# A change to a kernel

A Trainium2 kernel in Tile. Each change is traced through the code before it is run; then its result is given, and at the end why.

## The inputs

From the reference program:

~~~python
D_MODEL = 1024
BATCH = 1
SEQ = 1024
DEPTH = 2
CTX_LEN = 256
GRID_W = 64
N_MIXERS = 3
MIXER_POOL = 0
MIXER_ATTN = 1
MIXER_RET = 2
POOL_WINDOWS = (2, 4, 8, 16)
POOL_GROUP = D_MODEL // 4
ATTN_HEADS = 8
ATTN_KV_HEADS = 2
ATTN_HEAD_DIM = D_MODEL // ATTN_HEADS
ATTN_GROUP = ATTN_HEADS // ATTN_KV_HEADS
Q_BLOCK = 128
ROPE_THETA = 10000.0
RET_HEADS = 4
RET_DK = D_MODEL // RET_HEADS
RET_DV = 2 * D_MODEL // RET_HEADS
RET_CHUNK = 128
D_FF = 2816
CONV_WIDTH = 3
EPS = 1e-6
kernel_name = 'hybrid_pool_gqa_retention_convffn_dit'
_drawn_inputs = setup_inputs
def setup_inputs(seed: int = 0) -> dict:
    key = jax.random.key(seed)
    ks = jax.random.split(key, 22)
    n_pool, n_attn, n_ret = _layer_counts()
    d = D_MODEL
    def nrm(k, shape):
        return jax.random.normal(k, shape, jnp.float32)
    def w(k, shape, fan_in, gain=1.0):
        return nrm(k, shape) * (gain * fan_in ** -0.5)
    def ones_noise(k, shape):
        return 1.0 + 0.05 * nrm(k, shape)
    decay_base = jnp.asarray(np.log(2.0 ** (5 + np.arange(RET_HEADS)) - 1.0).astype(np.float32))
    return {
        'x': nrm(ks[0], (BATCH, SEQ, d)),
        'c': nrm(ks[1], (BATCH, d)),
        'ctx': nrm(ks[2], (BATCH, CTX_LEN, d)),
        'c_ctx': nrm(ks[3], (d,)),
        'ada_w': w(ks[4], (DEPTH, d, 6 * d), d, 0.5),
        'ada_b': 0.01 * nrm(ks[5], (DEPTH, 6 * d)),
        'norm_w': ones_noise(ks[6], (DEPTH, 2, d)),
        'pool_w': w(ks[7], (n_pool, 4, POOL_GROUP, POOL_GROUP), POOL_GROUP),
        'pool_b': 0.01 * nrm(ks[8], (n_pool, d)),
        'pool_scale': ones_noise(ks[9], (n_pool, d)),
        'attn_w_qkv': w(ks[10], (n_attn, d, (ATTN_HEADS + 2 * ATTN_KV_HEADS) * ATTN_HEAD_DIM), d),
        'attn_q_gain': ones_noise(ks[11], (n_attn, ATTN_HEAD_DIM)),
        'attn_k_gain': ones_noise(ks[12], (n_attn, ATTN_HEAD_DIM)),
        'attn_w_o': w(ks[13], (n_attn, ATTN_HEADS * ATTN_HEAD_DIM, d), ATTN_HEADS * ATTN_HEAD_DIM),
        'ret_w_in': w(ks[14], (n_ret, d, 2 * RET_HEADS * RET_DK + 2 * RET_HEADS * RET_DV), d),
        'ret_decay_logit': decay_base[None, None, :] + 0.1 * nrm(ks[15], (n_ret, 2, RET_HEADS)),
        'ret_gn_w': ones_noise(ks[16], (n_ret, RET_HEADS * RET_DV)),
        'ret_w_out': w(ks[17], (n_ret, RET_HEADS * RET_DV, d), RET_HEADS * RET_DV),
        'ffn_w_up': w(ks[18], (DEPTH, d, 2 * D_FF), d),
        'ffn_conv_w': w(ks[19], (DEPTH, CONV_WIDTH, 2 * D_FF), CONV_WIDTH),
        'ffn_conv_b': 0.01 * nrm(ks[20], (DEPTH, 2 * D_FF)),
        'ffn_w_down': w(ks[21], (DEPTH, D_FF, d), D_FF),
    }
def setup_inputs(seed=0):
    import zlib
    import numpy as np
    out = dict(_drawn_inputs(seed))
    spreads = {}
    factors = {'ctx': 8.0,
     'c_ctx': 3.441,
     'ada_b': 3.839,
     'pool_b': 8.0,
     'pool_scale': 3.914,
     'attn_q_gain': 8.0,
     'attn_k_gain': 8.0,
     'ffn_conv_b': 8.0}
    for name, (base, spread) in spreads.items():
        noise = np.random.default_rng([zlib.crc32(name.encode()), seed]).standard_normal(out[name].shape)
        drawn = base * np.exp(spread * noise) if base else spread * noise
        out[name] = __import__('jax').numpy.asarray(drawn.astype(out[name].dtype))
    for name, factor in factors.items():
        out[name] = (out[name] * factor).astype(out[name].dtype)
    return out
~~~

## The kernel

This version passes the check below. Parts that the changes do not touch are left out, as marked.

~~~python
from contextlib import ExitStack
import numpy as np
import concourse.bass as bass
import concourse.tile as tile
from concourse import mybir
from concourse.masks import make_identity
from concourse._compat import with_exitstack
F32 = mybir.dt.float32
F32R = mybir.dt.float32r
AF = mybir.ActivationFunctionType
ALU = mybir.AluOpType
AX = mybir.AxisListType
# ... lines 13 to 17 left out
LAT = 1024
CTX = 256
TOK = LAT + CTX
NT = TOK // P
NLT = LAT // P
# ... lines 23 to 25 left out
KVH = 2
HD = 128
# ... lines 28 to 33 left out
TM = 176
# ... lines 35 to 47 left out
def _band_table():
# ... lines 49 to 51 left out
    for g, w in enumerate(WINDOWS):
# ... lines 53 to 64 left out
def backbone(ctx: ExitStack, tc: tile.TileContext, io, out: bass.AP):
# ... lines 66 to 113 left out
    tm_lat, tm_ctx = at(TM, NLT, D), at(TM + 4 * NLT, NT - NLT, D)
    def tm(i, *cut):
        v = tm_lat[:, i] if i < NLT else tm_ctx[:, i - NLT]
        return v[:, cut[0] : cut[1]] if cut else v
    def tm_pair(i):
        return tm_lat[:, i : i + 2] if i < NLT else tm_ctx
# ... lines 120 to 125 left out
    def split(hi, lo, src, lo_eng=None):
        nc.scalar.copy(hi, src)
        (lo_eng or nc.gpsimd).tensor_tensor(out=lo, in0=src, in1=hi.bitcast(F32), op=ALU.subtract)
# ... lines 129 to 152 left out
    scaled = [at(112 + 2.125 * (3 + i), BAND) for i in range(NT)]
# ... lines 154 to 163 left out
    for i in range(NT):
        src = x_in[i * P : (i + 1) * P] if i < NLT else ctx_in[(i - NLT) * P : (i - NLT + 1) * P]
        nc.sync.dma_start(tm(i), src)
# ... lines 167 to 208 left out
    def rows_in(src, a, b):
        pt, n = one(), b - a
        nc.tensor.transpose(pt[:, 0:n], src[0:n], ident[0:n, 0:n])
# ... lines 212 to 224 left out
    def to_row(src, n, r, ps, stg):
        nc.tensor.transpose(ps[0 : n * KT, 0:P], src, ident)
# ... lines 227 to 257 left out
    ss, mm_, rs, tt_ = (st[:, q, 0:NT] for q in range(4))
# ... lines 259 to 266 left out
    def make_bands():
        o = 0
        for v in (1, 2):
            eng = nc.vector if v == 1 else nc.gpsimd
            eng.tensor_copy(bands[v], bands[0])
            for g, w in enumerate(WINDOWS):
# ... lines 273 to 277 left out
    def scale_band(i):
        v = 1 if i in (0, NLT) else 2 if i in (NLT - 1, NT - 1) else 0
        nc.vector.tensor_scalar(out=scaled[i], in0=bands[v], scalar1=rs[:, i : i + 1], scalar2=1.0,
                                op0=ALU.mult, op1=ALU.mult)
    def window(kt, o, n):
# ... lines 283 to 294 left out
        for q, (i, a, b, sh) in enumerate(parts):
# ... lines 296 to 298 left out
        split(hi, lo, ps[:, 0:n], nc.vector)
# ... lines 300 to 317 left out
    def mix(i):
        s = int(i >= NLT)
# ... lines 320 to 326 left out
    def mix_out(i, eng):
        y = ys()
        nc.vector.tensor_tensor(out=y, in0=mixps.pop(i), in1=mixrow[int(i >= NLT)], op=ALU.mult)
        eng.tensor_tensor(out=tm(i), in0=tm(i), in1=y, op=ALU.add)
    zs = at(152, KT, 32)
    def shift_a():
        nc.gpsimd.memset(zs, 0.0)
        for s in range(2):
            sh = mod[:, 0, 0, s]
            for g, w in enumerate(WINDOWS):
# ... lines 337 to 352 left out
    def add_bias(i, eng):
        eng.tensor_tensor(out=tm(i), in0=tm(i), in1=brow[int(i >= NLT)], op=ALU.add)
# ... lines 355 to 377 left out
    for i in range(NT):
# ... lines 379 to 381 left out
    on(20.5, lambda: rstd_of(5, NT))
    for i in range(NT):
# ... lines 384 to 391 left out
    for q, u in enumerate(units0[:5]):
# ... lines 393 to 409 left out
    for n, i in enumerate((0, 1, 8, 9, 2, 3, 4, 5, 6, 7)):
# ... lines 411 to 414 left out
    for n, i in enumerate((8, 9, 0, 1, 2, 3, 4, 5, 6, 7)):
# ... lines 416 to 433 left out
        acts = sorted(acts, key=lambda a: a[0])
# ... lines 435 to 460 left out
    place = {(j, op): slots[4 * j + n] for j in range(2) for n, op in enumerate(PLAIN)}
    place.update({(j, op): slots[(8 * (j - 1) + n) % 12] for j in range(2, NJ) for n, op in enumerate(OPS)})
# ... lines 463 to 472 left out
    def w0_make(j, op):
# ... lines 474 to 477 left out
        src = {"a11": a11, "a12": a12, "a21": a21, "a22": a22, "s1": sfa, "s2": sfb, "s3": sfa, "s4": sfb}[op]
# ... lines 479 to 485 left out
        split(*place[j, op], src)
# ... lines 487 to 514 left out
    def conv_ops(l, j, half, dst, src, n):
        cv, f = conv[l], half * NJ + j
        def ident():
            nc.scalar.activation(dst, src, AF.Identity, scale=cv[:, 1, f : f + 1], bias=cv[:, 3, f : f + 1])
        def tap(t):
            d = t - 1
            lo, hi = max(0, -d), min(n, n - d)
            nc.vector.scalar_tensor_tensor(out=dst[:, lo:hi], in0=src[:, lo + d : hi + d], scalar=cv[:, t, f : f + 1],
# ... lines 523 to 614 left out
    def put(items, j=None, p=None, every=0, also=()):
        also = list(also)
        t0 = span(pe)
        for n, item in enumerate(items):
# ... lines 619 to 652 left out
    acts = [(1, lambda: rstd_of(4, NLT))] + [(2, lambda i=i: norm2(i, i > 5)) for i in range(4, NLT)]
    acts += [(t_man, lambda: ctx.enter_context(tc.manual_schedule()))]
    acts += [(t_lat + 0.01 * q, lambda q=q: t0_subs(q)) for q in range(HK)]
    acts += [(t_lat + 2 + n, lambda m=m: t0_hi(m)) for n, m in enumerate((1, 0, 2, 3))]
    acts += [(t_lat + 6 + n, lambda m=m: t0_lo(m)) for n, m in enumerate((1, 0, 2, 3))]
    for j, t in ((0, end0), (1, end1)):
        acts += ctx_acts(j, end[j, "Gb"], end[j, "Vb"]) + lat_acts(j, t - 0.7 + 1.3 * j, t - 0.7, t + 4 + 6 * j, 3.8 + 4.5 * j)
    acts += [(t_raw + 0.1 * n, lambda op=op: w0_make(1, op)) for n, op in enumerate(PLAIN)]
    t_made = 0
    for j in range(2, NJ):
        if j < last:
            acts.append((max(t_made, use[j, "a11"][0] - 9) + 0.01, lambda j=j: w0_load(j + 1)))
        for n, op in enumerate(OPS):
# ... lines 666 to 697 left out
    def d0_split(n):
        if n < len(seq0):
            w, u = dw_raw.pop(n), dg_raw.pop(n)
            ws, gs = wd0(), tuple(x[:, 0 : u.shape[1]] for x in g0_sp())
            split(*gs, u, nc.vector)
            split(*ws, w)
# ... lines 704 to 721 left out
    def d0_out(i, half):
        c = half * 512
        v = tm(i, c, c + 512)
        nc.vector.tensor_tensor(out=v, in0=bank(BANKS0[i][half]), in1=g2rows[int(i >= NLT)][:, c : c + 512], op=ALU.mult)
# ... lines 726 to 755 left out
    def ada_reduce(u):
# ... lines 757 to 760 left out
        def add_up():
            ps = small()[:, 0:256]
            for s, acc in enumerate(av):
# ... lines 764 to 788 left out
    vlat, vc = at(TM + 32, NLT, KVH * HD), at(156, NT - NLT, KVH * HD)
# ... lines 790 to 796 left out
    def wq_split(cg, q, eng=None):
        hi, lo = (w[:, 2 * q : 2 * q + 2] for w in wq[cg])
        split(hi, lo, wraws.pop((cg, q)), eng)
    def stream(i):
        return int(i >= NLT)
# ... lines 802 to 820 left out
    def turn_tile(i, l, sub, xh, f, hi, lo, banks, on_act=False):
        for hf in range(2):
            turn_half(i, l, sub, hf, xh, f, banks(), on_act)
        split(hi, lo, f.rearrange("p (k t) -> p k t", k=KT))
    def prep_a(i):
        if i < NLT:
# ... lines 827 to 832 left out
    def prep_b(i, hf, pt, on_act=False):
        turn_half(i, 1, 0, hf, xh_, xf_, pt, on_act)
        if hf:
            split(*h1s[i % 2], xf_.rearrange("p (k t) -> p k t", k=KT), None if i else nc.vector)
# ... lines 837 to 839 left out
    def project(i, cg, bank_=None):
# ... lines 841 to 848 left out
        def evac():
            if cg < 2:
                nc.scalar.copy(qk[:, 4 * cg : 4 * cg + 4].rearrange("p h d -> p (h d)"), ps[0])
            else:
                nc.scalar.copy(qk[:, HEADS:NH].rearrange("p h d -> p (h d)"), ps[0][:, 0:256])
                nc.scalar.copy(vlat[:, i] if i < NLT else vc[:, i - NLT], ps[0][:, 256:512])
        return [(T3, lambda k=k: mm(k)) for k in range(KT)] + [(0, evac)]
    def shape_qk(i, which, part):
        lat = i < NLT
        h0, h1 = (0, HEADS) if which == "q" else (HEADS, NH)
        nh = h1 - h0
        qk = qks[i % 2]
        qv, tmp = qk[:, h0:h1], (qtmp7 if i == NLT - 1 and which == "q" else qtmp)[:, h0:h1]
        h_ = hs[:, :, 2 * (i % 2) + (which == "q"), 0:nh]
        if part == 0:
            nc.scalar.activation(tmp, qv, AF.Square)
            nc.vector.tensor_reduce(out=h_[:, 0], in_=tmp, axis=AX.X, op=ALU.add)
            rstd_a(h_[:, 0], HD, h_[:, 2])
            return
        if part == 1:
            rstd_b(h_[:, 0], HD, *(h_[:, q] for q in range(1, 4)))
            (nc.gpsimd if i == NLT - 1 and which == "q" else nc.vector).tensor_tensor(out=qv, in0=qv, in1=h_[:, 2, :, None].broadcast_to([P, nh, HD]), op=ALU.mult)
        eng = nc.gpsimd if which == "q" else nc.vector
        if part == 1:
            eng.tensor_tensor(out=qv, in0=qv, in1=gain[:, int(which == "k"), None].broadcast_to([P, nh, HD]),
                              op=ALU.mult)
            return
        for op in rope_ops(i, which) if lat else ():
            op()
    def rope_ops(i, which):
        late = i == NLT - 1 and which == "q"
        dve = nc.gpsimd if i >= NLT - 2 and which == "q" else nc.vector
# ... lines 881 to 903 left out
    def turn_k(i, pt=None):
# ... lines 905 to 908 left out
        split(kth[:, :, i * P : (i + 1) * P], ktl[:, :, i * P : (i + 1) * P], kv_, nc.vector)
    nc.vector.tensor_scalar(out=gain[:, 0], in0=gain[:, 0], scalar1=HD ** -0.5, scalar2=None, op0=ALU.mult)
    def shape_acts(i, which, *times):
        return [(t, lambda p=p: shape_qk(i, which, p)) for p, t in enumerate(times[: 3 if i < NLT else 2])]
    base = span(pe)
# ... lines 914 to 920 left out
    acts += [(base + 0.3, lambda: row_in(g2rows[1], 1)), (base + 0.2, lambda: row_in(g2rows[0], 0))]
    acts += [(base + 8 + q, lambda q=q: ada_load(q)) for q in range(2)]
    outs0 = [i for tiles in GROUPS0 for i in tiles]
    acts += [(base + 60 + n, lambda i=i: x0_get(i)) for n, i in enumerate(outs0[:2])]
    ada_ops = {u: [op for n, e in enumerate(ada_list) if e[0] == u for op in ada_op(n)] for u in range(6)}
    starts = {}
    def out_acts(i, t):
        n = outs0.index(i)
        r = [(t + 0.05 + 0.01 * half, lambda half=half: d0_out(i, half)) for half in range(2)]
        return r + ([(t + 0.08, lambda: x0_get(outs0[n + 2]))] if n + 2 < NT else [])
    t23 = Ring((bank(2), bank(3)))
    tp = Ring(bank(b) for b in (5, 6, 7))
    for g, tiles in enumerate(GROUPS0):
# ... lines 934 to 955 left out
        for a, i in enumerate(tiles):
# ... lines 957 to 963 left out
    acts += [(ta + 8 + 4.5 * n, op) for n, op in enumerate(op for u in range(3) for op in ada_ops[u])]
    acts += [(tb + 3, lambda: setattr(small, "items", [bank(4), bank(5)]))]
    acts += [(tc_ + 3, lambda: setattr(small, "items", [bank(2), bank(3)]))]
    for u, t in enumerate((tb + 12, tb + 60, tc_ + 10)):
        acts += [(t + 9 * n, fn) for n, fn in enumerate(ada_reduce(u))]
# ... lines 969 to 972 left out
    acts += [(tail + 1 + 0.1 * q, lambda q=q: wq_load(0, q)) for q in range(4)]
    acts += [(tail + 7 + 4 * q, lambda q=q: (wq_split(0, q), wq_load(1, q))) for q in range(4)]
    base = span(pe)
    acts += [(base + 0.5 + 1.5 * q, lambda q=q: wq_split(1, q, nc.vector if q % 2 else None)) for q in range(4)]
    acts += shape_acts(8, "k", tail + 13, tail + 15.5, 0) + [(base - 3, lambda: rope_in(0))]
    acts += shape_acts(9, "k", base + 0.3, base + 2, 0)
    for i in range(NLT - 1):
        body = project(i, 2)
        if i > 1:
            body += [(0.9, lambda i=i: turn_q(i - 2, tp))]
        if i == 0:
            body.insert(5, (0.2, lambda: turn_k(8)))
        if i == 1:
            body.insert(5, (0.2, lambda: turn_k(0)))
        body += prep_items(i + 1, tp) + project(i, 0)
        if i == 0:
            body += [(0.2, lambda: turn_k(9))]
        body += project(i, 1)
        acts += [(base + 16, lambda i=i: rope_in(i + 1))]
        acts += shape_acts(i, "k", base + (7.5 if i else 5.45), base + 9.5, base + 10)
        if i + 2 < NLT:
            acts += [(base + 7.2, lambda i=i: prep_a(i + 2)), (base + 10.5, lambda i=i: prep_s(i + 2))]
        end = base + span(body)
        acts += shape_acts(i, "q", *(end + 0.1, end + 1.5, end + (13 if i < NLT - 2 else 14)))
        if i:
            body += [(0.2, lambda i=i: turn_k(i))]
        pe += body
        base += span(body)
    NHG = HEADS // KVH
    NU = NLT * KVH
    vh, vl = hl(0, NT, KVH * HD)
    probs = [at(o, TOK) for o in (20, 25, 148, 104, 153, 96, TM + 32, 137, 142)]
    qsp = [(at(30, NHG, P, r=True), at(109, NHG, P, r=True)), (at(TM + 37, NHG, P, r=True), at(101, NHG, P, r=True))]
    qsp1 = hl(32, NHG, P)
    pts = Ring(hl(o, 512) for o in (160, 164, 168, 172))
    ptb = Ring(bank(b) for b in (5, 6))
    woh, wol = hl(32, KT, D)
    woraw = Ring([at(132, D)])
    def q_split(u):
        i, kv = divmod(u, KVH)
        qh, ql = qsp1 if u == 1 else qsp[u % 2]
        split(qh, ql, tm(i, kv * 512, (kv + 1) * 512).rearrange("p (h t) -> p h t", h=NHG))
    def score(u, h):
        i, kv = divmod(u, KVH)
        qh, ql = qsp1 if u == 1 else qsp[u % 2]
        par = h % 2
        parts = ((0, 512), (512, 512), (1024, 256)) if par == 0 else ((256, 512), (768, 512), (0, 256))
        for o, n in parts:
            mm3(psum[:, par * TOK + o : par * TOK + o + n], qh[:, h], ql[:, h],
                kth[:, kv, o : o + n], ktl[:, kv, o : o + n], True, True)
    def soft_max(u, h):
        par = h % 2
        pb, s_ = probs[(4 * u + h) % len(probs)], stt[:, 4 * (u % 2) + h]
        nc.vector.tensor_scalar(out=pb, in0=psum[:, par * TOK : (par + 1) * TOK], scalar1=-1.0, scalar2=None,
                                op0=ALU.mult, op1=ALU.min, accum_out=s_[:, 0:1])
    def soft_exp(u, h):
        pb, s_ = probs[(4 * u + h) % len(probs)], stt[:, 4 * (u % 2) + h]
        nc.scalar.activation(pb, pb, AF.Exp, scale=-1.0, bias=s_[:, 0:1], accum_out=s_[:, 1:2])
    def soft_div(u, h):
        pb, s_ = probs[(4 * u + h) % len(probs)], stt[:, 4 * (u % 2) + h]
        nc.vector.reciprocal(s_[:, 2:3], s_[:, 1:2])
        nc.gpsimd.tensor_scalar(out=pb, in0=pb, scalar1=s_[:, 2:3], scalar2=1.0, op0=ALU.mult, op1=ALU.mult)
    turned = {}
    def turn_p(n):
        u, k = divmod(n, NT)
        pt = ptb()
        for h in range(NHG):
            nc.tensor.transpose(pt[:, h * P : (h + 1) * P], probs[(4 * u + h) % len(probs)][:, k * P : (k + 1) * P], ident)
        turned[n] = pts()
        split(*turned[n], pt, nc.vector)
    def pv(n):
        u, k = divmod(n, NT)
        i, kv = divmod(u, KVH)
        ph, pl = turned.pop(n)
        mm3(bank(7), vh[:, k, kv * HD : (kv + 1) * HD], vl[:, k, kv * HD : (kv + 1) * HD], ph, pl, k == 0, k == NT - 1)
        if k == NT - 1:
            nc.scalar.copy(tm(i, kv * 512, (kv + 1) * 512), bank(7))
    wos = {}
    def wo_load(k):
        wos[k] = woraw()
# ... lines 1053 to 1060 stand in the diff
    p70, p71 = project(i7, 0), project(i7, 1, bank(7))
    pe += project(i7, 2) + [(0.9, lambda: turn_q(i7 - 2, ptb))] + p70 + p71[:5] + [(0.2, lambda: turn_k(i7, ptb()))] + p71[5:]
    ahead = [(0, h) for h in range(NHG)] + [(1, 0), (1, 1)]
    for n, e in enumerate(ahead):
        t = span(pe) + TS
        pe += [(TS, lambda e=e: score(*e))]
        acts += [(t - 0.1, lambda e=e: soft_max(*e))]
# ... lines 1068 to 1075 stand in the diff
    grow, g2r, xr = at(104, D), at(128, D), at(148, D)
    def out_split(i):
        split(*osp[i % 2], tm(i).rearrange("p (h t) -> p h t", h=KT))
    def xr_load(i):
        nc.sync.dma_start(xr, x2_d[i * P : (i + 1) * P])
    def out_begin():
        row_in(grow, 2)
        out_split(0)
        xr_load(0)
        nc.scalar.activation(st[:, 3, 0:1], eps, AF.Sqrt)
    heads = {7: 1, 0: 2, 2: 3, 5: 0}
    NTOT = NU * NT
    small.items = ptb.items
    for q in range(2):
        ada_load(ADA0 + q)
    def ada_add(n):
        nc.gpsimd.tensor_tensor(out=accs[4], in0=accs[4], in1=ada_row1(n), op=ALU.add)
        if n + 2 < len(ada_list):
            ada_load(n + 2)
    extra = {}
    slots = [n for n in range(NT, NTOT) if n % NT in (4, 8)]
    for n, t in zip(range(ADA0, len(ada_list)), slots):
        u, k = ada_list[n]
        extra.setdefault(t, []).append(ada_ops[u][k])
        if k:
            extra.setdefault(t + 1, []).append(lambda n=n: ada_add(n))
        sums = ada_reduce(u) if k == KT - 1 else ()
        for m, fn in enumerate(sums):
            extra.setdefault(t + 5 + 5 * m, []).append(fn)
    wo_at = {2: 0, 4: 1, 6: 2, 8: 3, 10: 4, 13: 5, 14: 6, 15: 7}
    pend = [ahead[5]]
    side = {n: lambda i=i, hf=hf: turn_q(i, ptb, (hf,)) for n, i, hf in ((1, i7 - 1, 0), (3, i7 - 1, 1), (16, i7, 0), (19, i7, 1))}
    side[NTOT - NT] = out_begin
    side.update(zip((4, 6, 7, 9, 11, 13), [lambda: shape_qk(i7, "q", 1)] + rope_ops(i7, "q")))
    for n in range(NTOT):
        u, k = divmod(n, NT)
        if n + LOOK < NTOT:
            turn_p(n + LOOK)
        new = []
        if k in heads:
            h = heads[k]
            us = u + (2 if h < 2 else 1)
            if us < NU:
                score(us, h)
                new.append((us, h))
        pv(n)
        for e in pend:
            soft_exp(*e)
        divs, pend = pend, []
        for e in new:
            soft_max(*e)
        for e in divs:
            soft_div(*e)
        pend = new
        if k == 0 and u + 2 < NU:
            q_split(u + 2)
        if n in side:
            side[n]()
        for fn in extra.get(n, ()):
            fn()
        if u in wo_at and k == 1:
            wo_load(wo_at[u])
        if u in wo_at and k == 6:
            wo_split(wo_at[u])
    h3 = {0: (at(112, KT, 512, r=True), at(0, KT, 512, r=True)), 512: (at(16, KT, 512, r=True), at(152, KT, 512, r=True))}
    xh_ = at(132, D)
    mmb = Ring(bank(b) for b in (0, 1, 2, 3))
    tp = Ring(bank(b) for b in (4, 5, 6, 7))
    def out_half(i, half):
        oh, ol = osp[i % 2]
        ps = mmb()
        c = half * 512
        for k in range(KT):
            mm3(ps, oh[:, k], ol[:, k], woh[:, k, c : c + 512], wol[:, k, c : c + 512], k == 0, k == KT - 1)
        v = tm(i, c, c + 512)
        nc.vector.tensor_tensor(out=v, in0=ps, in1=grow[:, c : c + 512], op=ALU.mult)
        nc.vector.tensor_tensor(out=v, in0=v, in1=xr[:, c : c + 512], op=ALU.add)
    late_lo = []
    def turn3(i):
        f = tm(i)
# ... lines 1156 to 1158 left out
        if i == NLT - 2:
# ... lines 1160 to 1162 left out
        else:
            split(hi, lo, f.rearrange("p (k t) -> p k t", k=KT), nc.vector if i == NLT - 1 else None)
# ... lines 1165 to 1203 left out
    def w_split(j, which):
        if which == 5:
            split(*gate_of(j), wraw[j, 0])
        else:
            split(*sums_of(j)[which], sf_of(j)[which] if which < 4 else wraw[j, 1][:, HK:])
# ... lines 1209 to 1227 left out
    def up_acts(j, end):
# ... lines 1229 to 1231 left out
        def ident(half):
            f = half * NJ + j
            src = psum[:, b[1] * 512 : (b[1] + 2) * 512] if half == 0 else psum[:, 4 * 512 : 6 * 512]
            nc.scalar.activation(cs1[half], src, AF.Identity, scale=cv[:, 1, f : f + 1], bias=cv[:, 3, f : f + 1])
# ... lines 1236 to 1281 left out
    for i in range(NLT):
        if i + 1 < NLT:
# ... lines 1284 to 1288 left out
        if i + 1 < NLT:
# ... lines 1290 to 1292 left out
        if i == NLT - 1:
# ... lines 1294 to 1297 left out
        if i == NLT - 2:
            split(*value_early, wraw[0, 1])
# ... lines 1300 to 1307 left out
    pe.insert(10, (0.9, lambda: turn3(NLT - 1)))
# ... lines 1309 to 1319 left out
    acts = [(2, lambda: w_split(1, 1)), (4, lambda: t_op(0, 0, nc.vector)), (8, lambda: w_split(1, 2))]
    acts += [(8.1 + 0.1 * m, lambda m=m: t_op(m, 0, nc.vector)) for m in (1, 2, 3)]
    acts += [(9 + 0.1 * m, lambda m=m: t_op(m, 1, nc.vector)) for m in range(4)]
    acts += [(14 + 0.1 * n, lambda m=m, q=q: t_hi(m, q)) for n, (m, q) in enumerate(((1, 0), (0, 0), (1, 1), (0, 1)))]
    acts += [(18.5, lambda: t_lo(1, nc.vector)), (18.6, lambda: t_lo(0, nc.vector))]
    acts += [(18.7, lambda: w_split(1, 3)), (18.8, lambda: w_split(1, 0)), (18.9, lambda: w_load(2)), (20, lambda: w_split(1, 4)), (20.1, lambda: w_split(2, 5))]
    acts += [(19 + 0.1 * n, lambda m=m, q=q: t_hi(m, q)) for n, (m, q) in enumerate(((2, 0), (2, 1), (3, 0), (3, 1)))]
# ... lines 1327 to 1329 left out
    for j in range(2, NJ):
# ... lines 1331 to 1333 left out
        for q, which in enumerate((5, 1, 0, 2, 3, 4)):
# ... lines 1335 to 1355 left out
    def dn_split(n):
        if n < len(seq):
            w, u = dn_raw.pop(n)
            ws, gs = wd_sp(), tuple(x[:, 0 : u.shape[1]] for x in g_sp())
            split(*gs, u, nc.vector)
            split(*ws, w)
# ... lines 1362 to 1378 left out
    base = span(pe)
# ... lines 1380 to 1383 left out
    acts += [(base - 1, lambda: dn_split(2)), (base - 0.9, lambda: dn_load(6)), (base - 3, lambda: row_in(g2r, 3))]
    t = base
    AHEAD = 3
    for g, tiles in enumerate(GROUPS):
# ... lines 1388 to 1403 left out
        for a, i in enumerate(tiles):
# ... lines 1405 to 1431 left out
~~~

## The check

Each version is built for the chip and then run in the instruction-level simulator with its race detector on. The run must end, and the outputs must be finite and agree with the reference within bounds. A version can fail by a data race, a semaphore race, a deadlock, NaN or inf, wrong values, a read of memory that it has not written, or a refusal by the build. The simulator fills memory that was never written with NaN and refuses most reads of bytes that still belong to an earlier tile. Tile gives a tile its slot at its first write; tiles of one tag take their slots in the order in which the code first writes them, while other ready work may be reordered; a deadlock over slots is found when the kernel is built. The race detector takes semaphore waits and drains, with what follows from them, as order. Queue order serves between TensorE's matmuls and transposes, except in the row-tile case below; on another engine it does not order a compute instruction's write after an earlier compute instruction's read, whatever the distance. It also counts as data races, when nothing orders them, two engines on one PSUM bank and 32-partition quadrant, reads included; two matmuls from different row tiles of one tiling mode into one bank and quadrant; and two Pool instructions in which different Q7 cores both read or both write the same 16 partitions, the cores being counted from each operand's start partition. A wait on an engine's compute instruction covers its earlier compute instructions. Most reads of SBUF or PSUM bytes last written under another tensor's name are refused, padding included.

## Change 1, to the kernel above

~~~diff
--- before.py
+++ after.py
@@ -1053,8 +1053,8 @@
         nc.sync.dma_start(wos[k], io["attn_w_o"][0, k * P : (k + 1) * P])
     def wo_split(k):
         split(woh[:, k], wol[:, k], wos.pop(k))
-    def v_split(a, b, src):
-        split(vh[:, a:b], vl[:, a:b], src, nc.vector)
+    def v_split(k):
+        split(vh[:, k : k + 2], vl[:, k : k + 2], vlat[:, k : k + 2] if k < NLT else vc)
     LOOK = 3
     TS, TT = 2.5 * T3, 0.44
     i7 = NLT - 1
@@ -1068,8 +1068,8 @@
         if n < 5:
             acts += [(t, lambda e=e: soft_exp(*e)), (t + 2.4, lambda e=e: soft_div(*e))]
     acts += shape_acts(i7, "k", base + 5.3, base + 6.5, base + 7)
-    acts += [(base + 6, lambda: q_split(0)), (base + 11.5, lambda: q_split(1)), (base + 19.5, lambda: v_split(0, NLT, vlat)),
-             (base + 22, lambda: v_split(NLT, NT, vc)), (base + 22.1, lambda: shape_qk(i7, "q", 0))]
+    acts += [(base + 6, lambda: q_split(0)), (base + 11.5, lambda: q_split(1)), (base + 16.7, lambda: shape_qk(i7, "q", 0))]
+    acts += [(base + 18.5 + 1.6 * q, lambda q=q: v_split(2 * q)) for q in range(NT // 2)]
     pe += [(TT, lambda n=n: turn_p(n)) for n in range(LOOK)]
     play(pe, acts)
     osp = [hl(96, KT, P), hl(140, KT, P)]
~~~

### Trace

1. Hunks in order.
- Hunk 1: `v_split(a, b, src)` becomes `v_split(k)`. It splits `vlat[:, k:k+2]` or `vc` into `vh/vl[:, k:k+2]`. The `nc.vector` argument is dropped, so the subtract runs on gpsimd.
- Hunk 2: two `v_split` acts (base+19.5, base+22) become five, at base+18.5+1.6q, q = 0..4. `shape_qk(i7, "q", 0)` moves from base+22.1 to base+16.7. It reads `qks[1]` and writes `qtmp7` and `hs`.

2. Indices. NT = 10, NLT = 8. The calls are k=0 at 18.5, k=2 at 20.1, k=4 at 21.7, k=6 at 23.3, k=8 at 24.9. For k=8, `k < NLT` is false, so the source is `vc`, shape [P,2,256], matching `vh[:, 8:10]`. All ten tiles are covered once.

3. Engine legality. `nc.gpsimd.tensor_tensor(out=lo, in0=src, in1=hi.bitcast(F32))` has three `at`/`hl` operands in SBUF, none in PSUM. `q_split` also writes an `r=True` lo tile through gpsimd, so the dtype form builds. All operands span the full partition range from one start, so each Q7 core keeps its own 16 partitions.

4. Address map, in the units of `at` (KiB per partition: `tm_ctx` sits at `TM + 4 * NLT`, 4 KiB per 1024 fp32).
- `vlat = at(TM + 32, NLT, 256)`: 208 to 216, one unit per tile.
- `vc = at(156, 2, 256)`: 156 to 158.
- `probs` are 5 units each: [0] 20–25, [1] 25–30, [2] 148–153, [3] 104–109, [4] 153–158, [5] 96–101, [6] 208–213.
- `qsp[1][0]` = TM+37: 213–215.
- `vh, vl = hl(0, NT, 256)`: 0–20, if `hl` lays hi then lo; its body is left out.

`vc` overlaps `probs[4]`. `vlat` overlaps `probs[6]` and `qsp[1][0]`.

5. Is `vlat` overwritten before its last read? `probs[6]` is (u=1, h=2), written by `soft_max` in the `for n in range(NTOT)` loop at n=0 (`heads[0] = 2`, `us = 1`). `qsp[1]` is first used at u=3, since u=1 takes `qsp1`. Both are traced after `play(pe, acts)`, so every `vlat` read precedes them in trace order.

6. Is `vc` overwritten before its read? `ahead` = (0,0),(0,1),(0,2),(0,3),(1,0),(1,1). Entry n=4 is (1,0), index 4·1+0 = 4, so `soft_max` writes `probs[4]`, columns 768..1279 of which are `vc`. Its act time is t4 − 0.1, with t4 = base + S + 5·TS, where S is the span of `project(i7,2)`, 0.9, `p70`, `p71`, 0.2. Each `project` is 8·T3, so S = 24·T3 + 1.1, and t4 − 0.1 = base + 1.0 + 36.5·T3.

7. The value of T3 is left out. The printed constants bound it. TT = 0.44 for four 128-column fp32 transposes. `shape_acts(i7, "k", base + 5.3, ...)` must follow the evacuation of `project(i7, 2)` at 8·T3, so T3 ≤ 0.66. The passing code reads `vc` at base+22, so 1.0 + 36.5·T3 > 22 and T3 > 0.575. The new base+16.7 fits the end of `p71` at 24·T3 + 1.1 for T3 = 0.65, and three 512-column matmuls at about 216 ns each (the Trainium skill, TensorE: Matmul & The Clock Gate) give 0.65.

8. With T3 in 0.575–0.66, `soft_max(1,0)` sorts at base+22.0 to base+25.1. At T3 = 0.65 it is 1.0 + 23.725 = 24.725; at 0.64 it is 24.36. `v_split(8)` sorts at 24.9. It precedes the overwrite only if T3 > 23.9/36.5 = 0.6548. For nearly the whole range, the overwrite is traced first.

9. Following that order. `soft_max(1,0)` writes negated scores over 153–158. `v_split(8)` then reads 156–158. `soft_exp(1,0)` at t4 (24.825 for T3 = 0.65) is also before it; `soft_div` at t4+2.4 is after. Dependency tracking follows trace order, so the read is ordered after these writes and no race arises. `vh[:, 8:10]` receives exp values in (0,1] instead of the context V rows. These are finite.

10. Is that read refused as bytes under another name? `at` returns views (`at(TM, NLT, D)` is sliced directly, with hand-placed offsets), which points to one arena tensor; its definition is left out. In one arena the name is unchanged, the read proceeds, and every `pv` with k = 8, 9 multiplies by wrong V. `ctx` is scaled by 8 but normalised, and 256 of 1280 keys carry real weight, so the output error is large.

11. The moved `shape_qk(i7, "q", 0)`. It needs heads 4–7 evacuated from `p71`, at 24·T3 + 1.1: 16.7 for T3 = 0.65, 16.46 for 0.64. This is on or before the act. If it were early, `qks[1]` holds tile 5's finite q, again giving wrong values. The address of `qtmp7` is left out.

12. Writes to `vh/vl` now start at 18.5, after `p71` ends at about 16.7 and after `vlat[:, 7]` is evacuated at 8·T3. `probs[0]` begins at 20, outside 0–20. `pv(0)` is traced after `play`, so the V splits are all in place.

13. Weighing. No build refusal, deadlock or unordered access appears. The leading fault is `v_split(8)` reading `vc` after `probs[4]` has covered it, which holds for T3 ≤ 0.654. A pass needs T3 of about 0.655–0.66, a narrow window. The forecast is finite wrong values, with a refused read as the lesser alternative.

Verdict before the run: it gives wrong values (chance of passing: 22 in 100).

### Result

The version read memory that it had not written, or went out of bounds.

~~~text
RuntimeError: Attempt to read data for sbuf tensor a159744_512_1118 (id: 181) accessed memory that's potentially conflicting with
  - a156672_1280_1129 (line 98, id: 191)
~~~

## Trying a fix

Step 8 found this fault. `a159744_512_1118`, the tensor being read, is `vc` (156 · 1024 bytes, 512 elements); `a156672_1280_1129` is `probs[4]` (153 · 1024 bytes, 1280 elements). The read is refused rather than wrong. `v_split(8)` must precede `soft_max(1, 0)`.

~~~diff
--- before.py
+++ after.py
@@ -1070,5 +1070,5 @@
     acts += shape_acts(i7, "k", base + 5.3, base + 6.5, base + 7)
     acts += [(base + 6, lambda: q_split(0)), (base + 11.5, lambda: q_split(1)), (base + 16.7, lambda: shape_qk(i7, "q", 0))]
-    acts += [(base + 18.5 + 1.6 * q, lambda q=q: v_split(2 * q)) for q in range(NT // 2)]
+    acts += [(base + 18.5 + 1.6 * n, lambda k=k: v_split(k)) for n, k in enumerate((8, 0, 2, 4, 6))]
     pe += [(TT, lambda n=n: turn_p(n)) for n in range(LOOK)]
     play(pe, acts)
~~~

`v_split(8)` now sorts at `base + 18.5`, before `soft_max(1, 0)` at `base + 22` or later. The five pieces and their engines stay. `vlat` is read until `base + 24.9`, but its overwriters come in the later loop. The early write covers 8 to 10 and 18 to 20, likely free once `p71` ends. The main risk is `shape_qk(i7, "q", 0)` at `base + 16.7`, which may precede the last evacuation and which the first fault could hide. Chance of passing: 80 in 100.

The patched version passed the check.

The run confirms that reading `vc` before `soft_max(1, 0)` ends the refusal, and that the early write to `vh/vl[:, 8:10]` and `shape_qk(i7, "q", 0)` at `base + 16.7` pass; the patched version was not run on a chip. It cures the fault by order alone and keeps the five pieces. "Likely free once `p71` ends" was a guess at left-out lines, and "`base + 22` or later" was inferred, since `T3` and `play` are left out too. It gives up only the ascending tile order.

## Why change 1 failed

The deciding rule comes from the check: most reads of SBUF or PSUM bytes last written under another tensor's name are refused, and this one was. Before the change, `v_split(NLT, NT, vc)` at `base + 22` was early enough to be played before `soft_max(1, 0)`; nothing but that time protected the read.

If a chip runs the read after that write, as the simulator did, `vh/vl[:, 8:10]` would hold softmax data instead of context V (not run).

The trace in hindsight. Steps 4, 6 and 8 hold. Step 10 went wrong: "which points to one arena tensor ... In one arena the name is unchanged, the read proceeds". It took the slicing of the result of `at` as evidence, after noting that the definition of `at` is left out. That slicing fits a separate tensor per call equally well, and the message shows a name and id for each. The code binds `vc` and `probs` by separate `at` calls, so the refusal belonged first in step 13. Step 9's "Dependency tracking follows trace order" is not shown by the printed code across two names; the run shows only that the read came after the write. The doubt in step 11 about `shape_qk(i7, "q", 0)` at `base + 16.7` is no fault: the patched version keeps it and passes.

To carry over. When a change delays a read of a hand-placed buffer, list every other allocation over those bytes and compare the new time with the first of their writes that follows the buffer's own. If that write comes before the read under a separate allocation, expect a refused read before wrong values.
